# A change to a kernel

A Trainium2 kernel in Tile. Each change is traced through the code before it is run; then its result is given, and at the end why.

## The inputs

From the reference program:

~~~python
D_MODEL = 1024
BATCH = 1
SEQ = 512
DEPTH = 1
R_HEADS = 8
R_HEAD_DIM = 64
R_WIDTH = R_HEADS * R_HEAD_DIM
DECAY_LORA = 64
ICLR_LORA = 64
GATE_LORA = 160
LNX_EPS = 64e-5
R_COLS = 3 * R_WIDTH + DECAY_LORA + ICLR_LORA + GATE_LORA
N_Q_HEADS = 8
N_KV_HEADS = 2
GQA = N_Q_HEADS // N_KV_HEADS
HEAD_DIM = 64
N_WIDTH = N_Q_HEADS * HEAD_DIM
KV_WIDTH = N_KV_HEADS * HEAD_DIM
N_COLS = N_WIDTH + 6 * KV_WIDTH + 3 * N_Q_HEADS
CMP_BLOCK = 32
CMP_STRIDE = 16
CMP_HIDDEN = 256
SEL_BLOCK = 64
SEL_TOPK = 16
WINDOW = 512
Q_BLOCK = 128
ROPE_THETA = 500000.0
ROT_DIM = HEAD_DIM // 4
IN_COLS = R_COLS + N_COLS
MIX_WIDTH = R_WIDTH + N_WIDTH
D_FF = ((8 * D_MODEL + 3 * 256 - 1) // (3 * 256)) * 256
NORM_EPS = 1e-6
MASK = -1e30
FORCE = 1e6
kernel_name = "hymba_rwkv7_nsa_hybrid_layer"
~~~

The reference program's inputs, by name, type and shape:

~~~text
x: float32 [1, 512, 1024]
positions: int32 [1, 512]
norm_mix: float32 [1, 1024]
w_in: float32 [1, 1024, 3128]
mu_shift: float32 [1, 1824]
w0: float32 [1, 512]
w2: float32 [1, 64, 512]
a0: float32 [1, 512]
a2: float32 [1, 64, 512]
g2: float32 [1, 160, 512]
k_k: float32 [1, 512]
k_a: float32 [1, 512]
r_k: float32 [1, 8, 64]
lnx_w: float32 [1, 512]
lnx_b: float32 [1, 512]
pe_k: float32 [1, 32, 64]
wk1: float32 [1, 2048, 256]
bk1: float32 [1, 256]
wk2: float32 [1, 256, 64]
pe_v: float32 [1, 32, 64]
wv1: float32 [1, 2048, 256]
bv1: float32 [1, 256]
wv2: float32 [1, 256, 64]
w_out: float32 [1, 1024, 1024]
norm_ffn: float32 [1, 1024]
w_gate: float32 [1, 1024, 2816]
w_up: float32 [1, 1024, 2816]
w_down: float32 [1, 2816, 1024]
norm_final: float32 [1024]
~~~

## The kernel

This version passes the check below.

~~~python
import math
from contextlib import ExitStack
import concourse.bass as bass
import concourse.tile as tile
from concourse import mybir
from concourse._compat import with_exitstack
F32 = mybir.dt.float32
F32R = mybir.dt.float32r
BF16 = mybir.dt.bfloat16
I32 = mybir.dt.int32
AF = mybir.ActivationFunctionType
OP = mybir.AluOpType
AX = mybir.AxisListType
PSUM = bass.MemoryType.PSUM
S, D = 512, 1024
NT, KB = S // 128, D // 128
RW, NW = 512, 512
RCOLS, INC = 1824, 3128
DFF = 2816
HD = 64
NCH = S // 64
EPS, LNX_EPS = 1e-6, 64e-5
MASK = -1e30
DECAY = math.exp(-0.5)
INV_FREQ = [1.0, 0.1939227432012558, 0.03760603070259094, 0.007292664609849453, 0.0014142135623842478,
            0.00027424818836152554, 5.3182957344688475e-05, 1.0313385246263351e-05]
TWO_PI = 6.283185
def turn_parts(n, bits=12):
    from fractions import Fraction
    pi = Fraction(314159265358979323846264338327950288419716939937510582097494459, 10 ** 62)
    rest, parts, unit = 1 / (2 * pi), [], Fraction(1, 2 ** 14)
    for _ in range(n):
        q = int(rest / unit)
        parts.append(float(q * unit))
        rest -= q * unit
        unit /= 2 ** bits
    return parts
@with_exitstack
def hybrid_layer(ctx: ExitStack, tc: tile.TileContext, x, positions, norm_mix, w_in, mu_shift, w0, w2, a0, a2,
                 g2, k_k, k_a, r_k, lnx_w, lnx_b, pe_k, wk1, bk1, wk2, pe_v, wv1, bv1, wv2, w_out, norm_ffn,
                 w_gate, w_up, w_down, norm_final, out):
    nc = tc.nc
    PE, DVE, ACT, POOL = nc.tensor, nc.vector, nc.scalar, nc.gpsimd
    sb = ctx.enter_context(tc.tile_pool(name="sb", bufs=1))
    pp = ctx.enter_context(tc.tile_pool(name="pp", bufs=1, space=PSUM))
    PS_BUFS = {"ra": 2, "rb": 1, "pj": 2, "s": 2, "o": 1}
    def ps(tag, shape=(128, 512), dtype=F32):
        return pp.tile(list(shape), dtype, name="ps_" + tag, tag=tag, bufs=PS_BUFS[tag])
    SB_BUFS = {"L": 4, "b8": 6, "t4": 3, "t2": 3, "wraw": 2, "whi": 2, "wlo": 2}
    def st(shape, tag, bufs=1, dtype=F32):
        return sb.tile(list(shape), dtype, name=tag, tag=tag, bufs=SB_BUFS.get(tag, bufs))
    xf = x.rearrange("b s d -> (b s) d")
    of = out.rearrange("b s d -> (b s) d")
    w_in, w_out, w_gate, w_up, w_down = (w.rearrange("l a b -> (l a) b") for w in (w_in, w_out, w_gate, w_up, w_down))
    def bcast_row(v):
        return bass.AP(tensor=v.tensor, offset=v.offset, ap=[[0, 128], [1, D]])
    def load(src, n):
        b = src.shape[0] // 128
        raw = st([128, 2048], "wraw")[:, 0:b * n].rearrange("p (k n) -> p k n", n=n)
        nc.sync.dma_start(raw, src.rearrange("(k p) n -> p k n", p=128))
        return raw
    kvw = RCOLS + NW
    ident = st([128, 128], "ident")
    POOL.memset(ident, 1.0)
    POOL.affine_select(ident, ident, pattern=[[1, 128]], compare_op=OP.is_equal, fill=0.0, base=0, channel_multiplier=-1)
    eps_t = st([128, 3], "eps")
    POOL.memset(eps_t[:, 0:1], EPS)
    POOL.memset(eps_t[:, 1:2], LNX_EPS)
    ACT.activation(eps_t[:, 2:3], eps_t[:, 0:1], AF.Sqrt)
    xt = st([128, NT, D], "L")
    gain = st([128, D], "t4")
    raw0 = st([128, 2048], "wraw").rearrange("p (k n) -> p k n", n=256)
    w0v = w_in[:, kvw:kvw + 256].rearrange("(k p) n -> p k n", p=128)
    nc.sync.dma_start(xt[:, 0], xf[0:128])
    nc.sync.dma_start(gain, bcast_row(norm_mix))
    for k in (0, 4):
        nc.sync.dma_start(raw0[:, k:k + 4], w0v[:, k:k + 4])
    for t in range(1, NT):
        nc.sync.dma_start(xt[:, t], xf[t * 128:(t + 1) * 128])
    raw1 = load(w_in[:, 1536:1792], 256)
    scr = st([128, 520], "t2")
    rows, per, posf4 = scr[0:64, 0:128], scr[0:32, 128:256], scr[0:4, 256:384]
    posi = scr[0:4, 384:512].bitcast(I32)
    POOL.memset(rows, 0.0)
    row0 = {}
    at = 0
    for name, v, n in (("mu", mu_shift, 14), ("w0", w0, 4), ("a0", a0, 4), ("k_k", k_k, 4), ("k_a", k_a, 4),
                       ("r_k", r_k, 4), ("lnx_w", lnx_w, 4), ("lnx_b", lnx_b, 4), ("bk1", bk1, 2), ("bv1", bv1, 2)):
        row0[name] = at
        nc.sync.dma_start(rows[at:at + n, :], bass.AP(tensor=v.tensor, offset=v.offset, ap=[[128, n], [1, 128]]))
        at += n
        if name == "mu":
            nc.sync.dma_start(rows[at:at + 1, 0:32], bass.AP(tensor=v.tensor, offset=v.offset + 1792, ap=[[32, 1], [1, 32]]))
            at += 1
    nc.sync.dma_start(posi, positions.rearrange("b (t p) -> (b t) p", p=128))
    cm = st([128, 1024], "t4")
    wc2 = cm[:, 0:256].rearrange("p (a u d) -> p a u d", a=2, u=2)
    posci = st([64, 1], "posci", dtype=I32)
    POOL.memset(posci, 0)
    for g in range(2):
        nc.sync.dma_start(posci[g * 32:g * 32 + 31], bass.AP(tensor=positions.tensor, offset=positions.offset + 31,
                                                               ap=[[16, 31], [1, 1]]))
    for a, w in enumerate((pe_k, pe_v)):
        nc.sync.dma_start(per[a * 16:(a + 1) * 16], w.rearrange("l (j q) d -> (l j) (q d)", q=2))
    lora = st([128, RW], "lora")
    nc.sync.dma_start(lora[0:64], w2.rearrange("l a b -> (l a) b"))
    nc.sync.dma_start(lora[64:128], a2.rearrange("l a b -> (l a) b"))
    g2m = g2.rearrange("l a b -> (l a) b")
    g2a = st([128, RW], "g2a")
    g2b = st([32, RW], "g2b")
    nc.sync.dma_start(g2a, g2m[0:128])
    nc.sync.dma_start(g2b, g2m[128:160])
    for a, w in enumerate((wk2, wv2)):
        nc.sync.dma_start(wc2[:, a], w.rearrange("l (u p) d -> p (l u) d", p=128))
    def split(src, hi, lo, pool=False):
        if pool:
            POOL.tensor_copy(hi, src)
        else:
            ACT.activation(hi, src, AF.Copy)
        (POOL if pool else DVE).tensor_sub(lo, src, hi.bitcast(F32))
    def parts(raw, tags=("whi", "wlo"), pool=False):
        b, n = raw.shape[1:]
        hi, lo = (st([128, 2048], tag, 2, F32R) for tag in tags)
        v = [t[:, 0:b * n].rearrange("p (k n) -> p k n", n=n) for t in (hi, lo)]
        with tc.high_priority():
            for k in range(0, b, max(b // 2, 1)):
                e = k + max(b // 2, 1)
                split(raw[:, k:e], v[0][:, k:e], v[1][:, k:e], pool)
        return v
    def weights(src, n):
        return parts(load(src, n))
    def mm3(o, lh, ll, rh, rl, start, stop):
        PE.matmul(o, lh, rh, start=start, stop=False)
        PE.matmul(o, lh, rl, start=False, stop=False)
        PE.matmul(o, ll, rh, start=False, stop=stop)
    def rstd_of(src):
        junk = st([128, D], "t2", dtype=BF16)
        ss = st([128, 4], "ss", 4)
        ACT.activation(junk, src, AF.Square, accum_out=ss[:, 0:1])
        ACT.activation(ss[:, 1:2], ss[:, 0:1], AF.Sqrt, scale=1.0 / D, bias=eps_t[:, 0:1])
        DVE.reciprocal(ss[:, 2:3], ss[:, 1:2])
        return ss[:, 2:3]
    def norm_transposed(src, gain, hT, lT):
        xn2 = st([128, 2, D], "b8")
        for t in range(NT):
            s = src(t)
            r = rstd_of(s)
            xn = xn2[:, t % 2]
            DVE.scalar_tensor_tensor(xn, s, r, gain, op0=OP.mult, op1=OP.mult)
            for k0 in range(0, KB, 4):
                p = ps("s")
                for k in range(4):
                    PE.transpose(p[:, k * 128:(k + 1) * 128], xn[:, (k0 + k) * 128:(k0 + k + 1) * 128], ident)
                pv = p.rearrange("p (k n) -> p k n", n=128)
                sl = slice(t * 128, (t + 1) * 128)
                split(pv, hT[:, k0:k0 + 4, sl], lT[:, k0:k0 + 4, sl])
            yield
    turn = [0]
    def pj():
        turn[0] += 1
        return ps(("pj", "ra")[turn[0] % 2])
    def proj_tile(w, c0, m=128):
        p = pj()
        for k in range(KB):
            mm3(p[0:m], w[0][:, k, c0:c0 + m], w[1][:, k, c0:c0 + m], xh[:, k], xl[:, k], k == 0, k == KB - 1)
        return p
    def proj_tok(w, t):
        n = w[0].shape[2]
        p = pj()
        sl = slice(t * 128, (t + 1) * 128)
        for k in range(KB):
            mm3(p[:, 0:n], xh[:, k, sl], xl[:, k, sl], w[0][:, k], w[1][:, k], k == 0, k == KB - 1)
        return p[:, 0:n]
    def mix(p, j, o, m=128):
        tm = st([128, S + 1], "t2")
        DVE.memset(tm[0:m, 0:1], 0.0)
        ACT.activation(tm[0:m, 1:S + 1], p[0:m], AF.Copy, scale=cs[0:m, j:j + 1])
        DVE.scalar_tensor_tensor(o, p[0:m], omu[0:m, j:j + 1], tm[0:m, 0:S], op0=OP.mult, op1=OP.add)
    def rotate(o, src, tab):
        m, tt, n = src.shape[0:3]
        ACT.activation(o[:, :, :, 16:64], src[:, :, :, 16:64], AF.Copy)
        ta, tb = (st([128, 8, 16], "rot", 2)[0:m, 0:tt * n].rearrange("p (t n) d -> p t n d", t=tt) for _ in range(2))
        cosv, sinv = (v[:, :, None, :].to_broadcast([m, tt, n, 16]) for v in tab)
        DVE.tensor_mul(ta, src[:, :, :, 0:16], cosv)
        for a in (0, 8):
            DVE.tensor_mul(tb[:, :, :, a:a + 8], src[:, :, :, 8 - a:16 - a], sinv[:, :, :, a:a + 8])
        POOL.tensor_add(o[:, :, :, 0:16], ta, tb)
    def ch(v):
        return v.rearrange("p (c t) -> p c t", t=64)
    identb = st([128, 128], "identb", dtype=BF16)
    DVE.tensor_copy(identb, ident)
    ident2 = st([128, 64], "ident2")
    DVE.tensor_add(ident2, ident[:, 0:64], ident[:, 64:128])
    ones2 = st([128, 128], "ones2")
    POOL.memset(ones2, 0.0)
    POOL.memset(ones2[0:64, 0:64], 1.0)
    POOL.memset(ones2[64:128, 64:128], 1.0)
    negb = st([128, 128], "negb", dtype=BF16)
    POOL.memset(negb, 0.0)
    POOL.affine_select(negb, negb, pattern=[[-1, 128]], compare_op=OP.is_ge, fill=MASK, base=0, channel_multiplier=1)
    amask = st([128, 2, 64], "amask")
    POOL.memset(amask, 1.0)
    for c in range(2):
        h = amask[c * 64:(c + 1) * 64]
        POOL.affine_select(h[:, 0], h[:, 0], pattern=[[1, 64]], compare_op=OP.is_gt, fill=0.0, base=0, channel_multiplier=-1)
        POOL.affine_select(h[:, 1], h[:, 1], pattern=[[1, 64]], compare_op=OP.is_ge, fill=0.0, base=0, channel_multiplier=-1)
    smask = st([128, S], "smask")
    POOL.memset(smask, 1.0)
    POOL.memset(smask.rearrange("p (c t) -> p c t", t=64)[:, :, 0], 0.0)
    cvalid = st([128, NT, 32], "cvalid")
    POOL.memset(cvalid, 1.0)
    POOL.affine_select(cvalid, cvalid, pattern=[[128, NT], [-16, 32]], compare_op=OP.is_ge, fill=0.0, base=-31, channel_multiplier=1)
    POOL.memset(cvalid[:, :, 31], 0.0)
    cneg = st([128, NT, 32], "cneg")
    DVE.tensor_scalar(cneg, cvalid, -MASK, MASK, op0=OP.mult, op1=OP.add)
    hidT = cm[:, 256:512].rearrange("p (a u n) -> p a u n", a=2, u=2)
    epair = cm[:, 512:640].rearrange("p (q n) -> p q n", q=2)
    hs = cm[:, 672:928]
    pet = cm[:, 640:672].rearrange("p (a j) -> p a j", a=2)
    POOL.memset(epair, 1.0)
    for p in range(2):
        POOL.affine_select(epair[:, p], epair[:, p], pattern=[[-2, 64]], compare_op=OP.is_equal, fill=0.0, base=-p, channel_multiplier=1)
    xh = st([128, KB, S], "L", dtype=F32R)
    xl = st([128, KB, S], "L", dtype=F32R)
    norm = norm_transposed(lambda t: xt[:, t], gain, xh, xl)
    ctok = st([128, NT, 4, 64], "t4")
    for t in range(NT):
        next(norm)
        if t == 0:
            w0p = parts(raw0)
        ACT.activation(ctok[:, t].rearrange("p h d -> p (h d)"), proj_tok(w0p, t), AF.Copy)
    w1p = parts(raw1)
    pt = ps("s")
    PE.transpose(pt[:, 0:64], rows, ident[0:64, 0:64])
    cs = st([128, 64], "cs")
    DVE.tensor_copy(cs, pt[:, 0:64])
    PE.transpose(pt[:, 64:96], per, ident[0:32, 0:32])
    DVE.tensor_copy(cm[:, 640:672], pt[:, 64:96])
    def col(name, i):
        return cs[:, row0[name] + i:row0[name] + i + 1]
    nb1 = st([128, 4], "nb1")
    DVE.tensor_scalar(nb1, cs[:, row0["bk1"]:row0["bk1"] + 4], -1.0, None, op0=OP.mult)
    omu = st([128, 15], "omu")
    DVE.tensor_scalar(omu, cs[:, 0:15], -1.0, 1.0, op0=OP.mult, op1=OP.add)
    oka = st([128, 4], "oka")
    DVE.tensor_scalar(oka, cs[:, row0["k_a"]:row0["k_a"] + 4], -1.0, 1.0, op0=OP.mult, op1=OP.add)
    POOL.tensor_copy(posf4, posi)
    rsc = st([128, 13, 40], "t2")
    rsc = [rsc[:, i].rearrange("p (t f) -> p t f", f=8) for i in range(13)]
    ang = rsc[0]
    pos = st([128, 5], "pos")
    POOL.memset(pos, 0.0)
    pt = ps("s")
    PE.transpose(pt[:, 96:100], posf4, ident[0:4, 0:4])
    DVE.tensor_copy(pos[:, 0:4], pt[:, 96:100])
    POOL.tensor_copy(pos[0:64, 4:5], posci)
    invf = rsc[10][:, 0]
    for j, f in enumerate(INV_FREQ):
        POOL.memset(invf[:, j:j + 1], f)
    DVE.tensor_tensor(ang, pos[:, :, None].to_broadcast([128, 5, 8]), invf[:, None, :].to_broadcast([128, 5, 8]), op=OP.mult)
    hi_, lo_, y_, z_, acc, t_ = rsc[1:7]
    DVE.tensor_scalar(y_, ang, 4097.0, None, op0=OP.mult)
    DVE.tensor_sub(z_, y_, ang)
    DVE.tensor_sub(hi_, y_, z_)
    DVE.tensor_sub(lo_, ang, hi_)
    DVE.memset(acc, 0.0)
    def mod(v, magic):
        DVE.tensor_scalar(z_, v, magic, None, op0=OP.add)
        DVE.tensor_scalar(t_, z_, -magic, None, op0=OP.add)
        DVE.tensor_sub(v, v, t_)
    ONE = 1.5 * 2.0 ** 23
    for a in (hi_, lo_):
        for n, p in enumerate(turn_parts(5)):
            DVE.tensor_scalar(y_, a, p, None, op0=OP.mult)
            if n == 0:
                mod(y_, 1.5 * 2.0 ** 35)
            mod(y_, ONE)
            DVE.tensor_add(acc, acc, y_)
    mod(acc, ONE)
    cosf, sp, cp = rsc[7:10]
    DVE.tensor_scalar(cosf, acc, 0.25, None, op0=OP.add)
    mod(cosf, ONE)
    rope = st([128, 2, 5, 16], "rope")
    ACT.activation(sp, acc, AF.Sin, scale=TWO_PI)
    ACT.activation(cp, cosf, AF.Sin, scale=TWO_PI)
    for o in (0, 8):
        POOL.tensor_copy(rope[:, 0, :, o:o + 8], cp)
    POOL.tensor_scalar(rope[:, 1, :, 0:8], sp, -1.0, None, op0=OP.mult)
    POOL.tensor_copy(rope[:, 1, :, 8:16], sp)
    xk = st([128, 2, 2, 256], "t4")
    for a in range(2):
        p = ps("s", (128, 2, 256))
        for t in range(NT):
            for g in range(2):
                for q in range(2):
                    PE.matmul(p[q * 64:q * 64 + 64, g, t * 64:t * 64 + 64], ctok[:, t, a * 2 + g], epair[:, q], start=True, stop=True)
        ACT.activation(xk[:, a], p, AF.Copy)
    T = {"xk": xk}
    def job_lat(w):
        wa = st([128, S], "t2")
        mix(proj_tile(w, 0), 12, wa)
        gl = st([128, S], "gl")
        mix(proj_tile(w, 128), 13, gl)
        ACT.activation(wa[0:64], wa[0:64], AF.Tanh)
        sig = st([128, 4, S], "b8")
        ah = st([128, 4, S], "b8")
        for o, b, q in ((ah, "a0", 64), (sig, "w0", 0)):
            for i in range(4):
                p = ps("s")
                PE.matmul(p, lora[q:q + 64, i * 128:(i + 1) * 128], wa[q:q + 64], start=True, stop=True)
                ACT.activation(o[:, i], p, AF.Sigmoid, bias=col(b, i))
        ACT.activation(gl, gl, AF.Sigmoid)
        for i in range(4):
            DVE.tensor_tensor_scan(sig[:, i], smask, sig[:, i], 0.0, OP.mult, OP.add)
        T.update(cum=sig, ah=ah, gl=gl)
    def job_tail(w):
        p = proj_tile(w, 0, 56)
        gt = st([56, S], "gt")
        mix(p, 14, gt[0:32], 32)
        ACT.activation(gt[0:32], gt[0:32], AF.Sigmoid)
        ACT.activation(gt[32:56], p[32:56], AF.Sigmoid)
        gates = st([128, NT, 24], "gates")
        p = ps("o")
        for t in range(NT):
            PE.transpose(p[:, t * 64:t * 64 + 56], gt[:, t * 128:(t + 1) * 128], ident[0:56, 0:56])
        DVE.tensor_copy(gates, p[:, 0:256].rearrange("p (t c) -> p t c", c=64)[:, :, 32:56])
        T.update(gt=gt, gates=gates)
        ep = st([128, 4, NCH, 65], "kB")
        POOL.memset(ep[:, :, :, 0], 1.0)
        em = st([128, 4, S], "b8")
        ACT.activation(ep[:, :, :, 1:65], T["cum"].rearrange("p i (c t) -> p i c t", t=64), AF.Exp, scale=-DECAY)
        ACT.activation(em, T["cum"], AF.Exp, scale=DECAY)
        dend = st([128, 4, NCH], "dend")
        DVE.tensor_copy(dend, ep[:, :, :, 64])
        T.update(ep=ep, em=em, dend=dend)
    def rsqrt(o, x):
        y, b = (st([128, 16], "rs", 3)[:, 0:x.shape[1]] for _ in range(2))
        DVE.tensor_scalar(b.bitcast(I32), x.bitcast(I32), 1, None, op0=OP.logical_shift_right)
        DVE.tensor_scalar(y.bitcast(I32), b.bitcast(I32), -1.0, 1597463007.0, op0=OP.mult, op1=OP.add)
        for n in range(4):
            DVE.tensor_mul(b, x, y)
            DVE.scalar_tensor_tensor(b, b, -0.5, y, op0=OP.mult, op1=OP.mult)
            DVE.scalar_tensor_tensor(o if n == 3 else y, b, 1.5, y, op0=OP.add, op1=OP.mult)
    def job_k(half):
        def f(w):
            if "rar" not in T:
                T["rar"] = st([128, 4, 2, S], "L")
            if half == 0:
                T["tb"] = st([128, 4, 2, S], "L")
                T["rk"] = st([128, 4, S], "b8")
                T["rb"] = st([128, 4, S], "b8")
            ep, em, ah, rk = T["ep"], T["em"], T["ah"], T["rk"]
            kx, sq, kn, tk = (T["tb"][:, n] for n in range(4))
            pair = slice(half * 2, half * 2 + 2)
            pr = ps("s", (128, 2, NT, 2))
            for j in range(2):
                i = half * 2 + j
                mix(proj_tile(w, j * 128), 4 + i, kx[:, j])
                ACT.activation(sq[:, j], kx[:, j], AF.Square, scale=col("k_k", i))
                for t in range(NT):
                    PE.matmul(pr[:, j, t], sq[:, j, t * 128:t * 128 + 128], ones2[:, 0:128:64], start=True, stop=True)
            rn = st([128, 16], "rn", 2)
            DVE.tensor_scalar(rn, pr.rearrange("p j t q -> p (j t q)"), 1e-24, None, op0=OP.max)
            rsqrt(rn, rn)
            rx = sq.rearrange("p j (t q d) -> p (j t q) d", t=NT, q=2)
            ACT.activation(rx, rn[:, :, None].to_broadcast([128, 4 * NT, 64]), AF.Copy)
            for j in range(2):
                i = half * 2 + j
                p = ps("s")
                for t in range(NT):
                    PE.transpose(p[:, t * 128:t * 128 + 128], sq[:, j, t * 128:t * 128 + 128], ident)
                DVE.scalar_tensor_tensor(kn[:, j], kx[:, j], col("k_k", i), p, op0=OP.mult, op1=OP.mult)
                POOL.tensor_scalar(tk[:, j], ah[:, i], col("k_a", i), oka[:, i:i + 1], op0=OP.mult, op1=OP.add)
                DVE.tensor_mul(ch(T["rar"][:, i, 0]), ch(kn[:, j]), ep[:, i, :, 0:64])
            bt = sq
            DVE.scalar_tensor_tensor(bt, kn, -1.0, ah[:, pair], op0=OP.mult, op1=OP.mult)
            DVE.tensor_mul(T["rb"][:, pair], bt, em[:, pair])
            POOL.tensor_mul(tk, tk, kx)
            POOL.tensor_mul(rk[:, pair], tk, em[:, pair])
        return f
    def job_r(half):
        def f(w):
            if "rar" not in T:
                T["rar"] = st([128, 4, 2, S], "L")
            for j in range(2):
                i = half * 2 + j
                rx = st([128, S], "t2")
                mix(proj_tile(w, j * 128), i, rx)
                DVE.tensor_mul(ch(T["rar"][:, i, 1]), ch(rx), T["ep"][:, i, :, 1:65])
        return f
    def inner(a):
        rar, rb, abc = T["rar"], T["rb"], T["abc"]
        for t in range(NT):
            for par in range(2):
                p = ps("s", (128, 4, 64))
                q = slice(par * 64, par * 64 + 64)
                for i in range(4):
                    for c in range(2):
                        s0 = t * 128 + c * 64
                        PE.matmul(p[c * 64:c * 64 + 64, i], rb[q, i, s0:s0 + 64], rar[q, i, a, s0:s0 + 64], start=True, stop=True)
                DVE.tensor_mul(abc[:, t, :, a].rearrange("p (i q) s -> p i q s", q=2)[:, :, par], p,
                               amask[:, None, a].to_broadcast([128, 4, 64]))
    def solve():
        abc = T["abc"] = st([128, NT, 8, 2, 64], "L")
        inner(0)
        blk = st([128, 32, 32], "t4")
        for q in range(4):
            nc.sync.dma_start(dblk[32 * q:32 * q + 32].rearrange("m s t -> s m t"),
                              abc[32 * q:32 * q + 32].rearrange("p t h a s -> p (t h) a s")[:, :, 0, 32 * (q % 2):32 * (q % 2) + 32])
        nc.sync.dma_start(blk, dblk)
        T["blk"] = blk
    def solve2():
        blk = T["blk"]
        inv = st([128, 32, 32], "t4")
        POOL.memset(inv, 0.0)
        invd = inv.rearrange("p a b -> p (a b)")
        POOL.memset(bass.AP(tensor=invd.tensor, offset=invd.offset, ap=[list(invd.ap[0]), [33, 32]]), 1.0)
        tsol = st([128, 256], "t2")
        for s in range(31):
            n = 31 - s
            tv = tsol[:, 0:(s + 1) * n].rearrange("p (a b) -> p a b", b=n)
            POOL.tensor_mul(tv, inv[:, 0:s + 1, s:s + 1].to_broadcast([128, s + 1, n]),
                           blk[:, s:s + 1, s + 1:32].to_broadcast([128, s + 1, n]))
            POOL.tensor_add(inv[:, 0:s + 1, s + 1:32], inv[:, 0:s + 1, s + 1:32], tv)
        nc.sync.dma_start(dinv, inv)
    def solve4():
        ab = T["abc"][:, :, :, 0]
        for q in range(4):
            o = 32 * (q % 2)
            nc.sync.dma_start(ab[32 * q:32 * q + 32, :, :, o:o + 32].rearrange("p t h s -> p (t h) s"),
                              dinv[32 * q:32 * q + 32].rearrange("m r s -> r m s"))
        for t0 in (0, 2):
            yv = st([128, 2, 8, 32], "t2")
            p = ps("s", (128, 2, 8, 32))
            for c in range(2):
                DVE.transpose(yv[c * 64:c * 64 + 32].rearrange("p t h s -> p (t h) s"),
                              ab[c * 64:c * 64 + 32, t0:t0 + 2, :, 0:32].rearrange("p t h s -> p (t h) s"))
            lo_, hi_ = ((slice(o, o + 32), slice(o + 64, o + 96)) for o in (0, 32))
            for t in range(2):
                for h in range(8):
                    for l, u in zip(lo_, hi_):
                        PE.matmul(p[u, t, h], ab[l, t0 + t, h, 32:64], yv[l, t, h], start=True, stop=True)
            for u in hi_:
                ACT.activation(yv[u], p[u], AF.Copy)
            for t in range(2):
                for h in range(8):
                    for l, u in zip(lo_, hi_):
                        PE.matmul(p[l, t, h], yv[u, t, h], ab[u, t0 + t, h, 32:64], start=True, stop=True)
            for l in lo_:
                DVE.tensor_copy(ab[l, t0:t0 + 2, :, 32:64], p[l])
    def solve3():
        rb = T["rb"]
        inner(1)
        for i in range(4):
            POOL.tensor_mul(ch(rb[:, i]), ch(rb[:, i]), T["dend"][:, i, :, None].to_broadcast([128, NCH, 64]))
    def job_v(half):
        def f(w):
            if half == 0:
                T["rv"] = st([128, 4, S], "b8")
            for j in range(2):
                i = half * 2 + j
                mix(proj_tile(w, j * 128), 8 + i, T["rv"][:, i])
        return f
    def job_vt(w):
        vp = st([128, 2, 1024], "b8")
        T["vtok"] = vp[:, 0].rearrange("p (t b g d) -> p t b g d", t=NT, b=2, g=2)
        T["pg"] = vp[:, 1].rearrange("p (c a i d) -> p c a i d", c=2, a=2, i=4)
        for t in range(NT):
            p = proj_tok(w, t).rearrange("p (b g d) -> p b g d", b=2, g=2)
            rotate(T["vtok"][:, t], p, (rope[:, 0, t:t + 1].to_broadcast([128, 2, 16]), rope[:, 1, t:t + 1].to_broadcast([128, 2, 16])))
    def to_tokens(w, j, scale=1.0):
        p = proj_tile(w, j * 128)
        xs = st([128, S], "t2")
        ACT.activation(xs, p, AF.Copy, scale=scale)
        p = ps("pj")
        for t in range(NT):
            PE.transpose(p[:, t * 128:t * 128 + 128], xs[:, t * 128:t * 128 + 128], ident)
        return p.rearrange("p (t h d) -> p t h d", t=NT, h=2)
    def job_ks(w):
        kB = st([128, 2, 2, S], "kB", dtype=F32R)
        ks = st([128, 4, S], "b8", dtype=F32R)
        kA = st([128, 2, 2, S], "b8", dtype=F32R)
        kd = ks[:, 0:2].rearrange("p x (t a d) -> p (x t) a d", a=2, d=64).rearrange("p (g t) a d -> p g t a d", g=2)
        kl = ks[:, 2].rearrange("p (t g d) -> p t g d", t=NT, g=2)
        kr = ks[:, 3].bitcast(F32).rearrange("p (t g d) -> p t g d", t=NT, g=2)
        for b in range(2):
            rotate(kr, to_tokens(w, b), (rope[:, 0, 0:4], rope[:, 1, 0:4]))
            for a in range(2):
                ACT.activation(kd[:, :, :, a].rearrange("p g t d -> p t g d"), kr, AF.Copy)
            DVE.tensor_sub(kl, kr, kd[:, :, :, 0].rearrange("p g t d -> p t g d").bitcast(F32))
            for g in range(3):
                p = ps("s")
                for t in range(NT):
                    v = kd[:, g, t].rearrange("p a d -> p (a d)") if g < 2 else kl[:, t].rearrange("p g d -> p (g d)")
                    PE.transpose(p[:, t * 128:t * 128 + 128], v.bitcast(F32), ident)
                if g < 2:
                    ACT.activation(kA[:, b, g], p, AF.Copy)
                else:
                    for o in range(2):
                        ACT.activation(kB[o * 64:o * 64 + 64, b, o], p[o * 64:o * 64 + 64], AF.Copy)
                        DVE.tensor_copy(kB[64 - o * 64:128 - o * 64, b, o], p[o * 64:o * 64 + 64])
        T.update(kA=kA, kB=kB)
    def job_qs(half):
        def f(w):
            if half == 0:
                T["qtok"] = st([128, NT, 8, 64], "b8")
            for j in range(2):
                i = half * 2 + j
                rotate(T["qtok"][:, :, 2 * i:2 * i + 2], to_tokens(w, j, 0.125), (rope[:, 0, 0:4], rope[:, 1, 0:4]))
        return f
    def job_cmp1(a, half):
        def f(w):
            if half == 0:
                T["ph"] = ps("o")
            win = st([128, 8, 2, 2, 32], "t4", dtype=F32R)
            wf = st([128, 8, 2, 31], "t2")
            POOL.memset(win.bitcast(F32)[:, :, :, :, 31], 0.0)
            x0 = T["xk"][:, a, :, half * 8:half * 8 + 1]
            xv = bass.AP(tensor=x0.tensor, offset=x0.offset, ap=[list(x0.ap[0]), [1, 8], [256, 2], [8, 31]])
            DVE.tensor_add(wf, xv, pet[:, a, half * 8:half * 8 + 8, None, None].to_broadcast([128, 8, 2, 31]))
            ACT.activation(win[:, :, 0, :, 0:31], wf, AF.Copy)
            DVE.tensor_sub(win[:, :, 1, :, 0:31], wf, win[:, :, 0, :, 0:31].bitcast(F32))
            for j in range(8):
                for x in range(2):
                    PE.matmul(T["ph"][:, 0:256], win[:, j].rearrange("p x g n -> p (x g n)"), w[x][:, j],
                              start=half + j + x == 0, stop=half * 8 + j + x == 16)
            if half == 1:
                ACT.activation(hs, T["ph"][:, 0:256], AF.Copy)
        return f
    def hidden(a, b1):
        for u in range(2):
            p = ps("s")
            PE.matmul(p[:, 0:64], hs[:, u * 128:u * 128 + 128], ident2, start=True, stop=True)
            sg = st([128, 64], "rot", 2)
            ACT.activation(sg, p[:, 0:64], AF.Exp, scale=-1.0, bias=nb1[:, a * 2 + u:a * 2 + u + 1])
            DVE.tensor_scalar(sg, sg, 1.0, None, op0=OP.add)
            DVE.reciprocal(sg, sg)
            DVE.scalar_tensor_tensor(hidT[:, a, u], p[:, 0:64], col(b1, u), sg, op0=OP.add, op1=OP.mult)
    def compressed():
        p = ps("s")
        for u in range(2):
            PE.matmul(p[0:64, 0:64], hidT[:, 0, u], wc2[:, 0, u], start=u == 0, stop=u == 1)
        kct = st([64, 1, 1, 64], "t2")
        rotate(kct, p[0:64, None, None, 0:64], (rope[0:64, 0, 4:5], rope[0:64, 1, 4:5]))
        kct = kct[:, 0]
        vcb = st([128, 2, 4, 64], "lora")
        POOL.memset(vcb, 0.0)
        for g in range(2):
            p = ps("s")
            rp = st([128, 2, 4, 32], "t2")
            ACT.activation(rp, hidT[:, 1, :, None, g * 32:g * 32 + 32].to_broadcast([128, 2, 4, 32]), AF.Copy)
            for u in range(2):
                PE.matmul(p[:, 0:64], rp[:, u].rearrange("p a n -> p (a n)"), wc2[:, 1, u], start=u == 0, stop=u == 1)
            for h in range(4):
                DVE.tensor_copy(vcb[h * 32:h * 32 + 32, g, h], p[h * 32:h * 32 + 32, 0:64])
        kcA = st([128, 2, 2, 32], "kcA", dtype=F32R)
        kc2 = st([64, 4, 64], "t2", dtype=F32R)
        for a in range(2):
            ACT.activation(kc2[:, a], kct[:, 0], AF.Copy)
        for a in range(2):
            DVE.tensor_sub(kc2[:, 2 + a], kct[:, 0], kc2[:, 0].bitcast(F32))
        p = ps("s")
        for a in range(2):
            PE.transpose(p[:, a * 64:a * 64 + 64], kc2[:, 2 * a:2 * a + 2].rearrange("p a d -> p (a d)").bitcast(F32), ident[0:64, 0:64])
        kcA0 = st([128, 64], "rot", 2)
        POOL.memset(kcA0, 0.0)
        ACT.activation(kcA[:, :, 0], p[:, 0:64].rearrange("p (g n) -> p g n", g=2), AF.Copy)
        DVE.tensor_copy(kcA[:, :, 1], kcA0.rearrange("p (g n) -> p g n", g=2))
        for g in range(2):
            gs = slice(g * 64, g * 64 + 64)
            ACT.activation(kcA[gs, g, 1], p[gs, 64 + g * 32:96 + g * 32], AF.Copy)
        T.update(vcb=vcb, kcA=kcA)
    dr = ctx.enter_context(tc.tile_pool(name="dr", bufs=1, space=bass.MemoryType.DRAM))
    dblk = dr.tile([128, 32, 32], F32, name="dblk")
    dinv = dr.tile([128, 32, 32], F32, name="dinv")
    def cols(c0, n=256):
        return lambda: load(w_in[:, c0:c0 + n], n)
    def load_tail():
        raw = st([128, 2048], "wraw")[:, 0:448].rearrange("p (k n) -> p k n", n=56)
        nc.sync.dma_start(raw[:, :, 0:32], w_in[:, 1792:1824].rearrange("(k p) n -> p k n", p=128))
        nc.sync.dma_start(raw[:, :, 32:56], w_in[:, 3104:3128].rearrange("(k p) n -> p k n", p=128))
        return raw
    def cmp_jobs(w1, a):
        m = w1.rearrange("l a b -> (l a) b")
        return [(lambda h=h: load(m[h * 1024:h * 1024 + 1024], 256), job_cmp1(a, h)) for h in range(2)]
    def load_kv(c):
        raw = st([128, 2048], "wraw").rearrange("p (k n) -> p k n", n=256)
        for b in range(2):
            c0 = kvw + 256 + c + 256 * b
            nc.sync.dma_start(raw[:, :, b * 128:b * 128 + 128], w_in[:, c0:c0 + 128].rearrange("(k p) n -> p k n", p=128))
        return raw
    mk, mv = cmp_jobs(wk1, 0), cmp_jobs(wv1, 1)
    def then(job, *fs):
        return job[0], lambda w: [f(w) if f is job[1] else f() for f in (job[1],) + fs]
    hk, hv = lambda: hidden(0, "bk1"), lambda: hidden(1, "bv1")
    jobs = [(None, job_lat), (load_tail, job_tail), (cols(1024), job_v(0)), mk[0], (cols(1280), job_v(1)), mk[1],
            then((cols(512), job_k(0)), hk), mv[0], (cols(768), job_k(1)), then(mv[1], solve, hv),
            then((cols(0), job_r(0)), compressed, solve2), then((cols(256), job_r(1)), solve3), (lambda: load_kv(128), job_vt),
            (lambda: load_kv(0), job_ks), (cols(RCOLS), job_qs(0)), (cols(RCOLS + 256), job_qs(1))]
    raws, w = [jobs[1][0]()], w1p
    for n, (_, f) in enumerate(jobs):
        if n + 2 < len(jobs):
            raws.append(jobs[n + 2][0]())
        wn = parts(raws.pop(0)) if raws else None
        f(w)
        w = wn
    solve4()
    rar, abc, rb, rk_, rv, dend, gl, gt = (T[n] for n in ("rar", "abc", "rb", "rk", "rv", "dend", "gl", "gt"))
    akd = st([128, 8, 2, 128], "whi")
    rbx = st([128, 2, 8, 128], "wlo")
    rbd, ybd = rbx[:, 0], rbx[:, 1]
    az = st([128, 8, 128], "t4")
    qt2 = st([128, 1024], "t4")
    sk, rh = (qt2[:, 512 * i:512 * i + 512].rearrange("p (i s) -> p i s", i=4) for i in range(2))
    wuv = st([128, 2048], "wraw")
    WU = wuv[:, 0:1024].rearrange("p (h n) -> p h n", h=8)
    vt, bt = (wuv[:, 1024 + 512 * i:1536 + 512 * i].rearrange("p (h n) -> p h n", h=8) for i in range(2))
    kt = st([128, 8, 64], "kt2")
    mst = st([128, 2, 4, 64], "smask")
    pg = T["pg"]
    for z in (akd, rbx):
        POOL.memset(z, 0.0)
    PQ = [(i, par, 2 * i + par, slice(par * 64, par * 64 + 64)) for i in range(4) for par in range(2)]
    def stage_a(t):
        tl = slice(t * 128, t * 128 + 128)
        for c in range(2):
            cr = slice(c * 64, c * 64 + 64)
            ACT.activation(rbd[cr, :, cr], abc[cr, t, :, 1], AF.Copy)
            ACT.activation(ybd[cr, :, cr], abc[cr, t, :, 0], AF.Copy)
        for par in range(2):
            p = ps("ra", (128, 4, 128))
            q = slice(par * 64, par * 64 + 64)
            for i in range(4):
                for c in range(2):
                    s0 = t * 128 + c * 64
                    PE.matmul(p[c * 64:c * 64 + 64, i], rk_[q, i, s0:s0 + 64], rar[q, i, :, s0:s0 + 64], start=True, stop=True)
            for c in range(2):
                cr = slice(c * 64, c * 64 + 64)
                DVE.tensor_mul(akd.rearrange("p (i q) a s -> p i q a s", q=2)[cr, :, par, :, cr], p[cr].rearrange("p i (a s) -> p i a s", a=2),
                               amask[cr, None].to_broadcast([64, 4, 2, 64]))
        dv = dend[:, :, 2 * t:2 * t + 2, None].to_broadcast([128, 4, 2, 64])
        DVE.tensor_mul(sk.rearrange("p i (c s) -> p i c s", c=2), rk_[:, :, tl].rearrange("p i (c s) -> p i c s", c=2), dv)
        for src, o in ((rar[:, :, 0, tl], az[:, :, 0:64]), (rv[:, :, tl], vt), (rb[:, :, tl], bt), (sk, kt)):
            p = ps("ra", (128, 4, 128))
            for i in range(4):
                PE.transpose(p[:, i], src[:, i], ident)
            pv = p.rearrange("p i (q d) -> p (i q) d", q=2)
            if o is vt:
                vs = st([128, 8], "vs", 2)
                DVE.tensor_reduce(vs, pv, axis=AX.X, op=OP.add)
                DVE.scalar_tensor_tensor(o, vs[:, :, None].to_broadcast([128, 8, 64]), -1.0 / 64, pv, op0=OP.mult, op1=OP.add)
            else:
                ACT.activation(o, pv, AF.Copy)
        p = ps("ra", (128, 8, 64))
        for h in range(8):
            PE.matmul(p[:, h], akd[:, h, 0], vt[:, h], start=True, stop=True)
        ACT.activation(az[:, :, 64:128], p, AF.Copy)
        for h0 in (0, 4):
            p = ps("ra", (128, 4, 128))
            for h in range(4):
                PE.matmul(p[:, h], ybd[:, h0 + h], az[:, h0 + h], start=True, stop=True)
            if h0:
                DVE.tensor_copy(WU[:, h0:h0 + 4], p)
            else:
                ACT.activation(WU[:, h0:h0 + 4], p, AF.Copy)
        p = ps("ra", (128, 4, 128))
        for h in range(8):
            i, q = h // 2, slice((h % 2) * 64, (h % 2) * 64 + 64)
            PE.matmul(p[q, i], WU[:, h, 0:64], rbd[:, h], start=True, stop=True)
        DVE.tensor_add(rh, p, rar[:, :, 1, tl])
        p = ps("ra", (128, 4, 128))
        for i0 in range(0, 8, 2):
            for i, _, h, q in PQ[i0:i0 + 2]:
                PE.matmul(p[q, i], vt[:, h], akd[:, h, 1], start=True, stop=False)
            for i, _, h, q in PQ[i0:i0 + 2]:
                PE.matmul(p[q, i], WU[:, h, 64:128], rbd[:, h], start=False, stop=True)
        ACT.activation(rar[:, :, 0, tl], p, AF.Copy)
        for c in range(2):
            cg = 2 * t + c
            cr = slice(c * 64, c * 64 + 64)
            p = ps("ra", (128, 2, 4, 64))
            for i0 in range(0, 8, 2):
                for i, _, h, q in PQ[i0:i0 + 2]:
                    PE.matmul(p[q, 0, i], WU[cr, h, 0:64], bt[cr, h], start=True, stop=True)
                for i, _, h, q in PQ[i0:i0 + 2]:
                    PE.matmul(p[q, 1, i], bt[cr, h], WU[cr, h, 64:128], start=True, stop=False)
                for i, _, h, q in PQ[i0:i0 + 2]:
                    PE.matmul(p[q, 1, i], kt[cr, h], vt[cr, h], start=False, stop=True)
            phi, gam = pg[:, c, 0], pg[:, c, 1]
            POOL.tensor_mul(phi, ident2[:, None, :].to_broadcast([128, 4, 64]), dend[:, :, cg:cg + 1].to_broadcast([128, 4, 64]))
            DVE.tensor_add(phi, phi, p[:, 0])
            ACT.activation(gam, p[:, 1], AF.Copy)
    def stage_b(t, M):
        ys = rar[:, :, 0, t * 128:t * 128 + 128]
        for c in range(2):
            cg = 2 * t + c
            cr = slice(c * 64, c * 64 + 64)
            phi, gam = pg[:, c, 0], pg[:, c, 1]
            if M is None:
                M = mst[:, 0]
                ACT.activation(M, gam, AF.Copy)
                continue
            Mn = mst[:, cg % 2]
            p = ps("rb", (128, 2, 4, 64))
            for i, par, h, q in PQ:
                PE.matmul(p[q, 0, i], phi[q, i], M[q, i], start=True, stop=True)
            for i, par, h, q in PQ:
                PE.matmul(p[q, 1, i], M[q, i], rh[q, i, cr], start=True, stop=True)
            DVE.tensor_add(Mn, p[:, 0], gam)
            DVE.tensor_add(ys[:, :, cr], p[:, 1], ys[:, :, cr])
            M = Mn
        return M
    def stage_c(t):
        tl = slice(t * 128, t * 128 + 128)
        ys = rar[:, :, 0, tl]
        tmp = abc[:, t, 0:4].rearrange("p h a s -> p h (a s)")
        ACT.activation(tmp, ys, AF.Square)
        p = ps("rb", (128, 4, 2))
        for i in range(4):
            PE.matmul(p[:, i], tmp[:, i], ones2[:, 0:128:64], start=True, stop=True)
        rn = st([128, 16], "rn", 2)[:, 0:8]
        DVE.tensor_scalar(rn, p.rearrange("p i q -> p (i q)"), 1.0 / 64, LNX_EPS, op0=OP.mult, op1=OP.add)
        rsqrt(rn, rn)
        p = ps("rb", (128, 4, 128))
        ACT.activation(tmp.rearrange("p i (q d) -> p (i q) d", q=2), rn[:, :, None].to_broadcast([128, 8, 64]), AF.Copy)
        for i in range(4):
            PE.transpose(p[:, i], tmp[:, i], ident)
        yc = ys
        DVE.tensor_mul(yc, ys, p)
        for i in range(4):
            DVE.scalar_tensor_tensor(tmp[:, i], rar[:, i, 1, tl], col("r_k", i), rk_[:, i, tl], op0=OP.mult, op1=OP.mult)
        p = ps("rb", (128, 4, 128))
        PE.matmul(p, ones2, tmp, start=True, stop=True)
        DVE.tensor_mul(tmp, p, rv[:, :, tl])
        def cb(name):
            return cs[:, row0[name]:row0[name] + 4, None].to_broadcast([128, 4, 128])
        DVE.tensor_mul(yc, yc, cb("lnx_w"))
        POOL.tensor_add(tmp, tmp, cb("lnx_b"))
        DVE.tensor_add(yc, yc, tmp)
        p = ps("rb", (128, 4, 128))
        for i in range(4):
            PE.matmul(p[:, i], g2a[:, i * 128:i * 128 + 128], gl[:, tl], start=True, stop=False)
            PE.matmul(p[:, i], g2b[:, i * 128:i * 128 + 128], gt[0:32, tl], start=False, stop=True)
        DVE.tensor_mul(yc, yc, p)
    M = None
    for t in range(NT):
        stage_a(t)
        if t > 0:
            stage_c(t - 1)
        M = stage_b(t, M)
    stage_c(NT - 1)
    qtok, vtok, gates, kA, kB, kcA, vcb = (T[n] for n in ("qtok", "vtok", "gates", "kA", "kB", "kcA", "vcb"))
    qT = st([128, 8, S], "L", dtype=F32R)
    q2r = st([128, 2, 8, 2, 64], "wlo", 2, F32R)
    prr = st([128, 4, S], "whi")
    for t in range(NT):
        q2 = q2r[:, t % 2]
        for g in range(2):
            hs = slice(g * 4, g * 4 + 4)
            ACT.activation(q2[:, hs, g], qtok[:, t, hs], AF.Copy)
            DVE.tensor_sub(q2[:, hs, 1 - g], qtok[:, t, hs], q2[:, hs, g].bitcast(F32))
            p = ps("s", (128, 4, 128))
            for h in range(4):
                PE.transpose(p[:, h], q2[:, g * 4 + h].rearrange("p a d -> p (a d)").bitcast(F32), ident)
            ACT.activation(qT[:, hs, t * 128:t * 128 + 128], p, AF.Copy)
    ptr = [st([128, 2, NT, 2, 128], tag) for tag in ("wraw", "wlo")]
    yn = st([128, 4, S], "b8")
    nu = 0
    zerob = st([128, 128], "zerob", dtype=BF16)
    POOL.memset(zerob, 0.0)
    for t in range(NT):
        n = (t + 1) * 128
        ql = slice(t * 128, t * 128 + 128)
        gv = gates[:, t].rearrange("p (h b) -> p b h", b=3)
        po = ps("o", (128, 4, 128))
        PE.matmul(po, zerob, identb[:, None, :].to_broadcast([128, 4, 128]), start=True, stop=False)
        pc = ps("s", (128, 8, 2, 32))
        for h in range(8):
            PE.matmul(pc[:, h], qT[:, h, ql], kcA[:, h // 4].rearrange("p a n -> p (a n)"), start=True, stop=True)
        sc = st([128, 8, 32], "t2")
        mx = st([128, 8], "mx", 2)
        den = st([128, 8], "den", 2)
        DVE.tensor_add(sc, pc[:, :, 0], cneg[:, t, None, :].to_broadcast([128, 8, 32]))
        DVE.tensor_add(sc, pc[:, :, 1], sc)
        DVE.tensor_reduce(mx, sc, axis=AX.X, op=OP.max)
        DVE.tensor_sub(sc, sc, mx[:, :, None].to_broadcast([128, 8, 32]))
        ACT.activation(sc, sc, AF.Exp)
        DVE.tensor_reduce(den, sc, axis=AX.X, op=OP.add)
        DVE.reciprocal(den, den)
        DVE.tensor_mul(den, den, gv[:, 0])
        POOL.tensor_mul(sc, sc, cvalid[:, t, None, :].to_broadcast([128, 8, 32]))
        DVE.tensor_mul(sc, sc, den[:, :, None].to_broadcast([128, 8, 32]))
        p = ps("pj", (128, 2, 128))
        for g in range(2):
            PE.transpose(p[:, g], sc[:, g * 4:g * 4 + 4].rearrange("p h n -> p (h n)"), ident)
        pcT = st([128, 2, 128], "t2")
        ACT.activation(pcT, p, AF.Copy)
        for i in range(4):
            PE.matmul(po[:, i], vcb[:, i // 2, i % 2 * 2:i % 2 * 2 + 2].rearrange("p h d -> p (h d)"), pcT[:, i // 2], start=False, stop=False)
        for b, g in ((b, g) for b in (1, 2) for g in range(2)):
            pTs = ptr[nu % 2]
            nu += 1
            for x in range(4):
                h = g * 4 + x
                pS = ps("s")
                PE.matmul(pS[:, 0:n], qT[:, h, ql], kA[:, b - 1, g, 0:n], start=True, stop=False)
                PE.matmul(pS[:, 0:n], qT[:, h, ql], kB[:, b - 1, g, 0:n], start=False, stop=False)
                PE.matmul(pS[:, t * 128:n], identb, negb, start=False, stop=True)
                m = st([128, 3], "m", 8)
                DVE.tensor_reduce(m[:, 0:1], pS[:, 0:n], axis=AX.X, op=OP.max, negate=True)
                pr = prr[:, x]
                ACT.activation(pr[:, 0:n], pS[:, 0:n], AF.Exp, bias=m[:, 0:1], accum_out=m[:, 1:2])
                DVE.reciprocal(m[:, 2:3], m[:, 1:2])
                POOL.tensor_scalar(pr[:, 0:n], pr[:, 0:n], m[:, 2:3], gv[:, b, h:h + 1], op0=OP.mult, op1=OP.mult)
                pT = ps("pj", (128, NT, 128))
                for j in range(t + 1):
                    PE.transpose(pT[:, j], pr[:, j * 128:j * 128 + 128], ident)
                if x % 2:
                    DVE.tensor_copy(pTs[:, x % 2, 0:t + 1, x // 2], pT[:, 0:t + 1])
                else:
                    ACT.activation(pTs[:, x % 2, 0:t + 1, x // 2], pT[:, 0:t + 1], AF.Copy)
            for j in range(t + 1):
                for par in range(2):
                    q = slice(par * 64, par * 64 + 64)
                    PE.matmul(po[q, 2 * g:2 * g + 2], vtok[:, j, b - 1, g], pTs[:, par, j], start=False, stop=False)
        PE.matmul(po, zerob, identb[:, None, :].to_broadcast([128, 4, 128]), start=False, stop=True)
        ACT.activation(yn[:, :, ql], po, AF.Copy)
    x2 = st([128, NT, D], "L")
    nc.sync.dma_start(x2, xf.rearrange("(t p) d -> p t d", p=128))
    gain2 = st([128, D], "t4")
    nc.sync.dma_start(gain2, bcast_row(norm_ffn))
    ORDER = ["s", "s", "pj", "pj", "ra", "ra", "o", "rb"]
    def accumulate(hi, lo, w, blocks, ahead=None):
        banks = [ps(o) for o in ORDER]
        ws = {}
        def run(ks, t):
            for f in range(2):
                for k in ks:
                    a, b = hi(k, t), lo(k, t)
                    wh, wl = (v[:, k % 2, f * 512:f * 512 + 512] for v in ws[k // 2])
                    mm3(banks[t * 2 + f], a, b, wh, wl, k == 0, k == blocks - 1)
        for n in range(blocks // 2):
            ws[n] = weights(w[n * 256:n * 256 + 256], D)
            if n < blocks // 2 - 2:
                for t in range(NT):
                    run((2 * n, 2 * n + 1), t)
        if ahead:
            ahead()
        for t in range(NT):
            run(range(blocks - 4, blocks), t)
            yield t, banks[2 * t:2 * t + 2]
    def jit(src):
        ring = st([128, 4, 2, S], "L", dtype=F32R)
        done = {}
        def part(j):
            def f(k, t):
                if k not in done:
                    done[k] = ring[:, k % 4]
                    split(src(k), done[k][:, 0], done[k][:, 1])
                return done[k][:, j, t * 128:t * 128 + 128]
            return f
        return part(0), part(1)
    def gate_up(f0):
        return [load(w[:, f0 * 128:f0 * 128 + 256], 256) for w in (w_gate, w_up)]
    first = []
    def ahead():
        first.extend(parts(r, ("b8", "b8")) for r in gate_up(0))
    fh = st([128, KB, S], "L", dtype=F32R)
    fl = st([128, KB, S], "L", dtype=F32R)
    norm = norm_transposed(lambda t: x2[:, t], gain2, fh, fl)
    for t, banks in accumulate(*jit(lambda k: rar[:, k, 0] if k < 4 else yn[:, k % 4]), w_out, 8, ahead):
        for f in range(2):
            sl = slice(f * 512, f * 512 + 512)
            DVE.tensor_add(x2[:, t, sl], banks[f], x2[:, t, sl])
        next(norm)
    NF = DFF // 128
    hid = []
    for f in range(0, NF, 4):
        h4 = st([128, 4, S], "b8")
        hid += [h4[:, i] for i in range(4)]
    for f0 in range(0, NF, 2):
        gu = [parts(r, pool=f0 == 2) for r in gate_up(f0)] if f0 else first
        pgu = [[ps("pj"), ps("ra")] for _ in range(2)]
        cuts = [slice(0, 512)] if f0 else [slice(0, 256), slice(256, 512)]
        for c, j in ((c, j) for c in cuts for j in range(2)):
            js = slice(j * 128, j * 128 + 128)
            for (wh, wl), p in zip(gu, pgu[j]):
                for k in range(KB):
                    mm3(p[:, c], wh[:, k, js], wl[:, k, js], fh[:, k, c], fl[:, k, c], k == 0, k == KB - 1)
            if c is cuts[-1]:
                sg = st([128, S], "t2")
                ACT.activation(sg, pgu[j][0], AF.Silu)
                DVE.tensor_mul(hid[f0 + j], sg, pgu[j][1])
    gain3 = st([128, D], "t4")
    nc.sync.dma_start(gain3, bcast_row(norm_final))
    o2 = st([128, 2, D], "b8")
    for t, banks in accumulate(*jit(lambda k: hid[k]), w_down, NF):
        xo, o = x2[:, t], o2[:, t % 2]
        rows = of[t * 128:(t + 1) * 128]
        if t < NT - 1:
            for f in range(2):
                sl = slice(f * 512, f * 512 + 512)
                DVE.tensor_add(xo[:, sl], banks[f], xo[:, sl])
            r = rstd_of(xo)
            DVE.scalar_tensor_tensor(o, xo, r, gain3, op0=OP.mult, op1=OP.mult)
            nc.sync.dma_start(rows, o)
            continue
        junk = st([128, D], "t2", dtype=BF16)
        ss = st([128, 4], "ss", 4)
        lo_, hi_ = slice(0, 512), slice(512, 1024)
        DVE.tensor_add(xo[:, lo_], banks[0], xo[:, lo_])
        ACT.activation(junk[:, lo_], xo[:, lo_], AF.Square, accum_out=ss[:, 0:1])
        DVE.tensor_scalar(ss[:, 0:1], ss[:, 0:1], 1.0 / D, EPS, op0=OP.mult, op1=OP.add)
        DVE.tensor_mul(o[:, lo_], xo[:, lo_], gain3[:, lo_])
        DVE.tensor_add(xo[:, hi_], banks[1], xo[:, hi_])
        ACT.activation(junk[:, hi_], xo[:, hi_], AF.Square, accum_out=ss[:, 1:2])
        ACT.activation(ss[:, 2:3], ss[:, 1:2], AF.Sqrt, scale=1.0 / D, bias=ss[:, 0:1])
        DVE.reciprocal(ss[:, 3:4], ss[:, 2:3])
        DVE.scalar_tensor_tensor(o[:, hi_], xo[:, hi_], ss[:, 3:4], gain3[:, hi_], op0=OP.mult, op1=OP.mult)
        ACT.activation(o[:, lo_], o[:, lo_], AF.Copy, scale=ss[:, 3:4])
        for sl in (hi_, lo_):
            nc.sync.dma_start(rows[:, sl], o[:, sl])
_INS = ['x', 'positions', 'norm_mix', 'w_in', 'mu_shift', 'w0', 'w2', 'a0', 'a2', 'g2', 'k_k', 'k_a', 'r_k', 'lnx_w',
        'lnx_b', 'pe_k', 'wk1', 'bk1', 'wk2', 'pe_v', 'wv1', 'bv1', 'wv2', 'w_out', 'norm_ffn', 'w_gate', 'w_up',
        'w_down', 'norm_final']
def kernel(**inputs):
    import numpy as _np
    import concourse.bacc as _bacc
    import concourse.tile as _tile
    from concourse import mybir as _mybir
    from concourse.bass_utils import run_bass_kernel_spmd as _run
    nc = _bacc.Bacc("TRN2", target_bir_lowering=False, num_devices=1)
    arrays, args = {}, []
    for name in _INS:
        a = _np.ascontiguousarray(inputs[name])
        arrays[f"in_{name}_dram"] = a
        args.append(nc.dram_tensor(f"in_{name}_dram", a.shape, _mybir.dt.from_np(a.dtype), kind="ExternalInput").ap())
    args.append(nc.dram_tensor("out_0_dram", (1, S, D), F32, kind="ExternalOutput").ap())
    with _tile.TileContext(nc, schedule_with_timeline_sim=True) as tc:
        hybrid_layer(tc, *args)
    r = _run(nc, [arrays], core_ids=[0])
    return r.results[0]["out_0_dram"]
~~~

## The check

Each version is built for the chip and then run in the instruction-level simulator with its race detector on. The run must end, and the outputs must be finite and agree with the reference within bounds. A version can fail by a data race, a semaphore race, a deadlock, NaN or inf, wrong values, a read of memory that it has not written, or a refusal by the build. The simulator fills memory that was never written with NaN and refuses most reads of bytes that still belong to an earlier tile. Tile gives a tile its slot at its first write; tiles of one tag take their slots in the order in which the code first writes them, while other ready work may be reordered; a deadlock over slots is found when the kernel is built.

## Change 1, to the kernel above

~~~diff
--- before.py
+++ after.py
@@ -46,7 +46,7 @@
     PS_BUFS = {"ra": 2, "rb": 1, "pj": 2, "s": 2, "o": 1}
     def ps(tag, shape=(128, 512), dtype=F32):
         return pp.tile(list(shape), dtype, name="ps_" + tag, tag=tag, bufs=PS_BUFS[tag])
-    SB_BUFS = {"L": 4, "b8": 6, "t4": 3, "t2": 3, "wraw": 2, "whi": 2, "wlo": 2}
+    SB_BUFS = {"L": 4, "b8": 6, "t4": 4, "t2": 4, "wraw": 3, "whi": 3, "wlo": 3}
     def st(shape, tag, bufs=1, dtype=F32):
         return sb.tile(list(shape), dtype, name=tag, tag=tag, bufs=SB_BUFS.get(tag, bufs))
     xf = x.rearrange("b s d -> (b s) d")
@@ -619,7 +619,7 @@
     mst = st([128, 2, 4, 64], "smask")
     pg = T["pg"]
     for z in (akd, rbx):
-        POOL.memset(z, 0.0)
+        DVE.memset(z, 0.0)
     PQ = [(i, par, 2 * i + par, slice(par * 64, par * 64 + 64)) for i in range(4) for par in range(2)]
     def stage_a(t):
         tl = slice(t * 128, t * 128 + 128)
~~~

### Trace

1. Hunk by hunk.
   - Hunk 1, `SB_BUFS`: "t4" 3→4, "t2" 3→4, "wraw" 2→3, "whi" 2→3, "wlo" 2→3. "L" stays 4 and "b8" stays 6. All are tags of the single pool `sb`.
   - Hunk 2, `POOL.memset(z, 0.0)` becomes `DVE.memset(z, 0.0)` for `akd` (tag "whi") and `rbx` (tag "wlo"). Both are float32 SBUF tiles of 128 partitions.

2. Which counts take effect? `st` passes `bufs=SB_BUFS.get(tag, bufs)`, so the table overrides the `2` given in `st([128, 2048], tag, 2, F32R)`. Every listed tag therefore really grows. A tag reserves its slot count times its largest tile.

3. Largest tile per grown tag, in bytes per partition.
   - "t4": `gain` [128, 1024] is 4096. `ctok`, `xk`, `blk`, `win` and `az` are also 4096.
   - "t2": `scr` [128, 520] is 2080, and `rsc` 13×40×4 is 2080.
   - "wraw", "whi", "wlo": [128, 2048] is 8192. `akd` 8×2×128×4, `rbx` 2×8×128×4 and `prr` 4×512×4 are 8192 as well.
   - Growth: 4096 + 2080 + 3×8192 = 30752 bytes.

4. Is there room for 30752 bytes? The Trainium skill (SBUF page) gives 224 KiB active per partition and about 208 KiB usable after the descriptor scratch, which is 212992 bytes. The large tags before the change:
   - "L": 4×16384 = 65536 (`xt` is 4×1024×4).
   - "b8": 6×8192 = 49152.
   - "t4": 12288. "t2": 6240.
   - "wraw", "whi", "wlo": 3×16384 = 49152.
   - Subtotal 182368.

5. The remaining tags of `sb`, each tile rounded up to 32 bytes:
   - 2048 each: `lora` (shared by `vcb`), `g2a`, `g2b`, `smask` (shared by `mst`), `gl`, `gt`, `kt2`; seven make 14336.
   - "kB": `ep` 4×8×65×4 = 8320.
   - 512 each: `ident`, `ones2`, `amask`, `cvalid`, `cneg`, `kcA`; 3072.
   - 256 each: `identb`, `ident2`, `negb`, `cs`, `zerob`; 1280.
   - `rope` 640, `gates` 384, `dend` 128, "rot" 2×512 = 1024; 2176.
   - "ss" 4×32 = 128, "rs" 3×64 = 192, "rn" 2×64 = 128, "vs", "mx" and "den" 64 each, "m" 8×32 = 256; 896.
   - `eps`, `posci`, `nb1`, `oka`, `pos` 32 each and `omu` 64; 224.
   - Subtotal 14336 + 8320 + 3072 + 1280 + 2176 + 896 + 224 = 30304.

6. Before the change: 182368 + 30304 = 212672, which is 320 bytes under 212992. That agrees with the passing build and shows a pool that was filled to the edge. After: 212672 + 30752 = 243424 bytes. This is 30432 over the usable limit, and also 14048 over the whole 224 KiB (229376). Even with the scratch counted as free, and with any rounding, the pool does not fit.

7. Could lifetimes rescue it? `sb` is opened once by `ctx.enter_context` and lives to the kernel's end. The other pools are `pp` in PSUM and `dr` in DRAM, so nothing shares or releases these bytes. Each of the five tags is used by far more tiles than its new count, so the added slots are not idle declarations: "wraw" alone is taken by `raw0`, `raw1` and each later `load`. The space finding stands.

8. Hunk 2: is a VectorE memset legal here? The destinations are float32 in SBUF from partition 0, with no PSUM operand. Readers of `akd` and `rbd` are PE matmuls in `stage_a`, and the later diagonal-block writes come from ACT and DVE. Those accesses go through the tiles, so Tile derives their write-after-write and read-after-write waits from the access history. The off-diagonal zeros still come before the first `PE.matmul(p[:, h], akd[:, h, 0], ...)`. This closes with the memset still covering all of `z`.

9. Would more slots disturb first-write order or shared-tag rotation? Extra slots only relax waits for a free slot, and no line addresses a slot by number: `ptr` holds two tile objects, one under "wraw" and one under "wlo". No deadlock arises from the count itself.

10. Weighing. The memset move is harmless in the code shown. The slot growth asks for 243424 bytes per partition against 212992, on every schedule and before any instruction runs. The forecast is that the build refuses the kernel for lack of SBUF space when the `sb` pool is allocated.

Verdict before the run: the build refuses it (chance of passing: 2 in 100).

### Result

The version was refused by the build.

~~~text
ValueError: Not enough space for pool "sb" with 237.71875 kb per partition, max_allocated=0 in MemoryType.SB. There was 207.8740234375 kb per partition left
  Pool allocated at kernel.py:44
  line 940, in kernel: hybrid_layer(tc, *args)
~~~

## Why change 1 failed

Another version passed the same check. Against the failing version:

~~~diff
--- before.py
+++ after.py
@@ -46,7 +46,7 @@
     PS_BUFS = {"ra": 2, "rb": 1, "pj": 2, "s": 2, "o": 1}
     def ps(tag, shape=(128, 512), dtype=F32):
         return pp.tile(list(shape), dtype, name="ps_" + tag, tag=tag, bufs=PS_BUFS[tag])
-    SB_BUFS = {"L": 4, "b8": 6, "t4": 4, "t2": 4, "wraw": 3, "whi": 3, "wlo": 3}
+    SB_BUFS = {"L": 4, "b8": 6, "t4": 3, "t2": 3, "wraw": 2, "whi": 2, "wlo": 2}
     def st(shape, tag, bufs=1, dtype=F32):
         return sb.tile(list(shape), dtype, name=tag, tag=tag, bufs=SB_BUFS.get(tag, bufs))
     xf = x.rearrange("b s d -> (b s) d")
@@ -606,23 +606,26 @@
         w = wn
     solve4()
     rar, abc, rb, rk_, rv, dend, gl, gt = (T[n] for n in ("rar", "abc", "rb", "rk", "rv", "dend", "gl", "gt"))
-    akd = st([128, 8, 2, 128], "whi")
+    two = st([128, 4096], "L")
+    akd2 = [v.rearrange("p (h a n) -> p h a n", a=2, n=128) for v in (st([128, 2048], "whi"), two[:, 0:2048])]
     rbx = st([128, 2, 8, 128], "wlo")
     rbd, ybd = rbx[:, 0], rbx[:, 1]
-    az = st([128, 8, 128], "t4")
+    az2 = [v.rearrange("p (h n) -> p h n", n=128) for v in (st([128, 1024], "t4"), two[:, 2048:3072])]
     qt2 = st([128, 1024], "t4")
     sk, rh = (qt2[:, 512 * i:512 * i + 512].rearrange("p (i s) -> p i s", i=4) for i in range(2))
     wuv = st([128, 2048], "wraw")
     WU = wuv[:, 0:1024].rearrange("p (h n) -> p h n", h=8)
-    vt, bt = (wuv[:, 1024 + 512 * i:1536 + 512 * i].rearrange("p (h n) -> p h n", h=8) for i in range(2))
-    kt = st([128, 8, 64], "kt2")
+    bt, vt0, vt1, kt1 = (v.rearrange("p (h n) -> p h n", h=8) for v in (wuv[:, 1024:1536], wuv[:, 1536:2048],
+                                                                      two[:, 3072:3584], two[:, 3584:4096]))
+    vt2, kt2 = (vt0, vt1), (st([128, 8, 64], "kt2"), kt1)
     mst = st([128, 2, 4, 64], "smask")
     pg = T["pg"]
-    for z in (akd, rbx):
+    for z in (rbx, *akd2):
         DVE.memset(z, 0.0)
     PQ = [(i, par, 2 * i + par, slice(par * 64, par * 64 + 64)) for i in range(4) for par in range(2)]
     def stage_a(t):
         tl = slice(t * 128, t * 128 + 128)
+        akd, az, vt, kt = (v[t % 2] for v in (akd2, az2, vt2, kt2))
         for c in range(2):
             cr = slice(c * 64, c * 64 + 64)
             ACT.activation(rbd[cr, :, cr], abc[cr, t, :, 1], AF.Copy)
~~~

Hunk 1 of the change raises the slot counts in `SB_BUFS`: "t4" and "t2" from 3 to 4, and "wraw", "whi" and "wlo" from 2 to 3. `st` passes `bufs=SB_BUFS.get(tag, bufs)`, so each count takes effect. One more slot costs 4096 bytes for "t4", 2080 for "t2" and 8192 for each of the other three, 30752 bytes per partition in all. The unchanged pool needs 182368 + 30304 = 212672 bytes, so the changed one needs 243424, which is exactly the 237.71875 KiB of the message.

The message gives 207.8740234375 KiB left, 212863 bytes. The request is 30561 bytes too large. The passing kernel fitted with 191 bytes to spare; that narrow margin was all that protected the same `st` calls. The message names `sb` as the pool that does not fit.

The rule, that a pool must fit in the SBUF left, is in the message. The Trainium skill (SBUF page) says about 208 KiB, slightly more than the message.

The repair puts the five counts back to 3, 3, 2, 2 and 2. That cures the fault, since the added request is gone. The move of the memset to VectorE has no part in it and stays in the passing version.

On a chip. The build refuses this version, so no program exists and nothing reaches a chip.

The trace in hindsight. The forecast was right. Step 6 decided it: its 243424 bytes equal the message's 237.71875 KiB to the byte.

The limit used there is too high: "320 bytes under 212992". The builder's limit is 207.8740234375 KiB, 212863 bytes, so the old pool of 212672 had 191 bytes to spare, and "30432 over the usable limit" should be 30561. The 212992 came from the skill's "about 208 KiB".

Step 5 assumed tiles "rounded up to 32 bytes", which no printed line states; the exact total bears it out. The figure "14048 over the whole 224 KiB" recounts correctly. Step 8's finding that the memset is harmless is consistent with the passing version, which keeps `DVE.memset(z, 0.0)`.

To carry over. When a change raises the `bufs` of a tag in a pool that lives for the whole kernel, multiply each added slot by that tag's largest tile, add it to the sum over every tag, and compare it with the SBUF left. Here that margin was 191 bytes.
